# A change to a kernel

A Trainium2 kernel in raw Bass for eight cores. Each change is traced through the code before it is run; then its result is given, and at the end why.

## The inputs

From the reference program:

~~~python
D_MODEL = 2048
BATCH = 8
SEQ = 2048
DEPTH = 1
N_META = 16
D_RNN = D_MODEL
N_RNN_BLOCKS = 8
RNN_BLOCK = D_RNN // N_RNN_BLOCKS
CONV_WIDTH = 4
LRU_C = 8.0
LRU_MIN_RAD = 0.9
LRU_MAX_RAD = 0.999
HEAD_DIM = 64
N_Q_HEADS = D_MODEL // HEAD_DIM
N_KV_HEADS = N_Q_HEADS // 8
GROUP = N_Q_HEADS // N_KV_HEADS
D_ATTN = N_Q_HEADS * HEAD_DIM
D_KV = N_KV_HEADS * HEAD_DIM
WINDOW = 128
BLOCK = 128
ROPE_THETA = 10000.0
NEG_INF = -1e30
N_BRANCHES = 2
LN_EPS = 1e-5
DEEPNORM_ALPHA = (2.0 * DEPTH) ** 0.25
DEEPNORM_BETA = (8.0 * DEPTH) ** -0.25
OFF_GR = D_RNN
OFF_Q = 2 * D_RNN
OFF_K = OFF_Q + D_ATTN
OFF_V = OFF_K + D_KV
OFF_GA = OFF_V + D_KV
OFF_G = OFF_GA + D_ATTN
D_IN = OFF_G + N_BRANCHES * D_MODEL
kernel_name = "hybrid_rglru_swa_sink_gated_merge"
def setup_inputs(seed: int = 0) -> dict:
    key = jax.random.key(seed)
    ks = jax.random.split(key, 24)
    f32 = jnp.float32
    nrm = lambda k, shape, scale: jax.random.normal(k, shape, f32) * scale
    u = jax.random.uniform(ks[12], (DEPTH, D_RNN), f32, LRU_MIN_RAD, LRU_MAX_RAD)
    s_rad = u ** (1.0 / LRU_C)
    lru_lambda = jnp.log(s_rad) - jnp.log1p(-s_rad)
    return {
        "x": jax.random.normal(ks[0], (BATCH, SEQ, D_MODEL), f32),
        "meta_tokens": nrm(ks[1], (N_META, D_MODEL), 1.0),
        "ln_emb_g": 1.0 + nrm(ks[2], (D_MODEL,), 0.01),
        "ln_emb_b": nrm(ks[3], (D_MODEL,), 0.01),
        "w_in": nrm(ks[4], (DEPTH, D_MODEL, D_IN), D_MODEL ** -0.5),
        "b_in": nrm(ks[5], (DEPTH, D_IN), 0.01),
        "conv_w": nrm(ks[6], (DEPTH, CONV_WIDTH, D_RNN), CONV_WIDTH ** -0.5),
        "conv_b": nrm(ks[7], (DEPTH, D_RNN), 0.01),
        "w_ra": nrm(ks[8], (DEPTH, N_RNN_BLOCKS, RNN_BLOCK, RNN_BLOCK), RNN_BLOCK ** -0.5),
        "b_ra": nrm(ks[9], (DEPTH, D_RNN), 0.01),
        "w_ri": nrm(ks[10], (DEPTH, N_RNN_BLOCKS, RNN_BLOCK, RNN_BLOCK), RNN_BLOCK ** -0.5),
        "b_ri": nrm(ks[11], (DEPTH, D_RNN), 0.01),
        "lru_lambda": lru_lambda,
        "sinks": nrm(ks[13], (DEPTH, N_Q_HEADS), 0.5),
        "w_rnn_out": nrm(ks[14], (DEPTH, D_RNN, D_MODEL), D_RNN ** -0.5 * DEEPNORM_BETA),
        "w_attn_out": nrm(ks[15], (DEPTH, D_ATTN, D_MODEL), D_ATTN ** -0.5 * DEEPNORM_BETA),
        "w_o": nrm(ks[16], (DEPTH, D_MODEL, D_MODEL), D_MODEL ** -0.5 * DEEPNORM_BETA),
        "b_o": nrm(ks[17], (DEPTH, D_MODEL), 0.01),
        "ln_g": 1.0 + nrm(ks[18], (DEPTH, D_MODEL), 0.01),
        "ln_b": nrm(ks[19], (DEPTH, D_MODEL), 0.01),
    }
~~~

## The kernel

This version passes the check below.

~~~python
import contextlib
import numpy as np
import ml_dtypes
import concourse.bass as bass
import concourse.mybir as mybir
from concourse.bass_utils import run_bass_kernel_spmd
F32 = mybir.dt.float32
BF16 = mybir.dt.bfloat16
AF = mybir.ActivationFunctionType
ALU = mybir.AluOpType
D = 2048
SEQ = 2048
NMETA = 16
NT = 1024
OFF_GR, OFF_Q, OFF_K, OFF_V, OFF_GA, OFF_G = 2048, 4096, 6144, 6400, 6656, 8704
D_IN = 12800
LN_EPS = 1e-5
ALPHA = 2.0 ** 0.25
ENGS = ("pe", "act", "dve", "pool", "sp")
SBUF_BYTES = 229376
RING = 4
class Space:
    def __init__(self, nbytes):
        self.n = nbytes // 4
        self.wsem = np.full((4, self.n), -1, np.int16)
        self.wval = np.zeros((4, self.n), np.int32)
        self.rd = {}
    def reader(self, s):
        if s not in self.rd:
            self.rd[s] = np.zeros((4, self.n), np.int32)
        return self.rd[s]
class Prog:
    def __init__(self, nc):
        self.nc = nc
        self.q = {e: [] for e in ENGS}
        self.cnt = {e: 0 for e in ENGS}
        self.seen = {e: {} for e in ENGS}
        self.ids = {}
        self.names = []
        self.total = {}
        self.space = {"S": Space(SBUF_BYTES), "P": Space(16384)}
        self.base = {}
        self.cache = {}
        self.keyw = {}
        self.keyr = {}
        for e in ENGS:
            self.sem(e)
    def sem(self, name):
        if name not in self.ids:
            self.ids[name] = len(self.names)
            self.names.append(name)
        return self.ids[name]
    def place(self, name, space, off):
        self.base[name] = (space, off)
    def runs(self, ap):
        t = ap.tensor.name
        key = (t, ap.offset, ap.ap, ap.dtype)
        if key in self.cache:
            return self.cache[key]
        space, base = self.base[t]
        esz = 2 if ap.dtype == BF16 else 4
        dims = [tuple(d) for d in ap.ap]
        row = dims[0][0]
        p0, off = ap.offset // row, ap.offset % row
        q0, q1 = p0 // 32, (p0 + dims[0][1] - 1) // 32 + 1
        free = [(s, c) for s, c in dims[1:] if s != 0 and c > 1]
        size = 1
        while free and free[-1][0] == size:
            size *= free.pop()[1]
        starts = [off]
        for s, c in free:
            starts = [x + s * i for x in starts for i in range(c)]
        out = []
        for x in starts:
            out.append(((base + x * esz) // 4, (base + (x + size) * esz + 3) // 4))
        r = (space, slice(q0, q1), out)
        self.cache[key] = r
        return r
    def need(self, eng, s, v, waits):
        if v <= 0 or (s == self.ids["pe"] and eng == "pe"):
            return
        if self.seen[eng].get(s, 0) >= v:
            return
        waits[s] = max(waits.get(s, 0), v)
    def deps(self, eng, reads, writes, keys_r=(), keys_w=()):
        waits = {}
        for ap in list(reads) + list(writes):
            space, qs, rr = self.runs(ap)
            sp = self.space[space]
            for a, b in rr:
                sem = sp.wsem[qs, a:b]
                lo, hi = int(sem.min()), int(sem.max())
                if hi < 0:
                    continue
                val = sp.wval[qs, a:b]
                if lo == hi:
                    self.need(eng, lo, int(val.max()), waits)
                else:
                    for s in np.unique(sem):
                        if s >= 0:
                            self.need(eng, int(s), int(val[sem == s].max()), waits)
        for ap in writes:
            space, qs, rr = self.runs(ap)
            for s, arr in self.space[space].rd.items():
                for a, b in rr:
                    self.need(eng, s, int(arr[qs, a:b].max()), waits)
        for k in keys_r:
            for s, v in self.keyw.get(k, {}).items():
                self.need(eng, s, v, waits)
        for k in keys_w:
            for src in (self.keyw, self.keyr):
                for s, v in src.get(k, {}).items():
                    self.need(eng, s, v, waits)
        for s, v in waits.items():
            self.seen[eng][s] = v
            self.q[eng].append(("wait", s, v))
    def commit(self, s, v, reads, writes, keys_r=(), keys_w=()):
        for ap in reads:
            space, qs, rr = self.runs(ap)
            arr = self.space[space].reader(s)
            for a, b in rr:
                arr[qs, a:b] = v
        for ap in writes:
            space, qs, rr = self.runs(ap)
            sp = self.space[space]
            for a, b in rr:
                sp.wsem[qs, a:b] = s
                sp.wval[qs, a:b] = v
                for arr in sp.rd.values():
                    arr[qs, a:b] = 0
        for k in keys_r:
            self.keyr.setdefault(k, {})[s] = v
        for k in keys_w:
            self.keyw[k] = {s: v}
            self.keyr[k] = {}
    def op(self, eng, fn, reads=(), writes=(), signal=True):
        self.deps(eng, reads, writes)
        s = self.ids[eng]
        self.commit(s, self.cnt[eng] + 1, reads, writes)
        if signal:
            self.cnt[eng] += 1
            self.q[eng].append(("op", fn, s, 1))
        else:
            self.q[eng].append(("op", fn, None, 0))
    def raw(self, eng, fn):
        self.q[eng].append(("op", fn, None, 0))
    def dma(self, queue, sem, parts):
        s = self.sem(sem)
        if self.total.get(s, 0) > 0:
            w = {}
            self.need(queue, s, self.total[s], w)
            for k, v in w.items():
                self.seen[queue][k] = v
                self.q[queue].append(("wait", k, v))
        for fn, r, w, kr, kw in parts:
            self.deps(queue, r, w, kr, kw)
            self.q[queue].append(("op", fn, s, 16))
        self.total[s] = self.total.get(s, 0) + 16 * len(parts)
        for fn, r, w, kr, kw in parts:
            self.commit(s, self.total[s], r, w, kr, kw)
    def finish(self):
        for e in ENGS:
            waits = {}
            for o in ENGS:
                if o != e:
                    self.need(e, self.ids[o], self.cnt[o], waits)
            for s, v in self.total.items():
                self.need(e, s, v, waits)
            for s, v in waits.items():
                self.q[e].append(("wait", s, v))
    def emit(self):
        nc = self.nc
        with contextlib.ExitStack() as st:
            sems = [st.enter_context(nc.semaphore("sem_" + n)) for n in self.names]
            block = st.enter_context(nc.Block())
            def replay(e, name):
                for item in self.q[name]:
                    if item[0] == "wait":
                        e.wait_ge(sems[item[1]], item[2])
                    else:
                        _, fn, s, inc = item
                        ins = fn(e)
                        if s is not None:
                            ins.then_inc(sems[s], inc)
            @block.tensor
            def _(e):
                replay(e, "pe")
            @block.scalar
            def _(e):
                replay(e, "act")
            @block.vector
            def _(e):
                replay(e, "dve")
            @block.gpsimd
            def _(e):
                replay(e, "pool")
            @block.sync
            def _(e):
                replay(e, "sp")
BASE, END = 20608, 229368
def build_program():
    nc = bass.Bass("TRN2", target_bir_lowering=False)
    P = Prog(nc)
    def din(name, shape, dt=F32):
        return nc.dram_tensor(name, list(shape), dt, kind="ExternalInput").ap()
    x_d = din("x", [SEQ, D])
    meta_d = din("meta", [NMETA, D])
    w_in_d = din("w_in", [98, 128, 16, 128])
    w_v_d = din("w_v", [128, 16, 256])
    w_g_d = din("w_g", [8, 128, 2, 2, 256])
    w_rnn_d = din("w_rnn_out", [16, 128, 16, 128])
    w_att_d = din("w_attn_out", [16, 128, 16, 128])
    w_o_d = din("w_o", [4, 128, 16, 512])
    cst_d = din("cst", [128, 516])
    ge_d = din("ge_bc", [128, D])
    be_d = din("be_bc", [128, D])
    bo_d = din("bo_bc", [128, D])
    lg_d = din("lg_bc", [128, D])
    lb_d = din("lb_bc", [128, D])
    cos_d = din("cos_t", [128, NMETA + SEQ])
    sin_d = din("sin_t", [128, NMETA + SEQ])
    sink_d = din("sink_rows", [8, 512])
    cb_d = din("cst_b", [128, 384 + 512], BF16)
    out_d = nc.dram_tensor("out", [SEQ, D], F32, kind="ExternalOutput").ap()
    r_d = nc.dram_tensor("r_s", [SEQ, D], F32, kind="Internal").ap()
    ht_d = nc.dram_tensor("ht_s", [128, 16, NT], BF16, kind="Internal").ap()
    sbuf_t = nc.alloc_sbuf_tensor_at("s_all", [128, (END - BASE) // 4], F32, offset=BASE)
    sbuf = sbuf_t[:]
    P.place(sbuf.tensor.name, "S", BASE)
    def sb(name, shape, dt, off):
        n = int(np.prod(shape)) * (2 if dt == BF16 else 4)
        assert BASE <= off and off + n <= END and off % 32 == 0, (name, off, n, END - off - n)
        w0, cnt = (off - BASE) // 4, int(np.prod(shape))
        v = sbuf[:, w0:w0 + (n + 3) // 4]
        if dt == BF16:
            v = v.bitcast(BF16)
        v = v[:, 0:cnt]
        if len(shape) == 2:
            v = v.rearrange("p (a b) -> p a b", a=shape[0])
        elif len(shape) == 3:
            v = v.rearrange("p (a b c) -> p a b c", a=shape[0], b=shape[1])
        return v
    top = [BASE]
    def bump(name, shape, dt):
        n = int(np.prod(shape)) * (2 if dt == BF16 else 4)
        t = sb(name, shape, dt, top[0])
        top[0] += (n + 31) // 32 * 32
        return t
    cst = bump("cst", [516], F32)
    cstb = bump("cstb", [896], BF16)
    bin_c, convw, convb = cst[:, 0:100], cst[:, 100:164], cst[:, 164:180]
    hbra, hbri, lam, bv_bc = cst[:, 180:196], cst[:, 196:212], cst[:, 212:228], cst[:, 228:484]
    identb, mask_c, mask_p = cstb[:, 0:128], cstb[:, 128:256], cstb[:, 256:384]
    ON = cstb[:, 384:896].rearrange("p (a b) -> p a b", a=8)
    hbin_c = bump("hbin", [100], F32)
    cl, hcl = bump("cl", [16], F32), bump("hcl", [16], F32)
    eps_t, one_t = bump("eps", [1], F32), bump("one", [1], F32)
    ones = bump("ones", [64], BF16)
    halo = bump("halo", [16, 3], F32)
    hlast = bump("hlast", [16], F32)
    mv_all = bump("mv", [17, 2], F32)
    rs_all = bump("rs", [17], F32)
    stats = [bump(f"stats{i}", [4, 6], F32) for i in range(2)]
    sums = [bump(f"sums{i}", [4, 2], F32) for i in range(3)]
    sred = [bump(f"sred{i}", [2, 2], F32) for i in range(2)]
    smean = [bump(f"smean{i}", [4], F32) for i in range(2)]
    KTP = bump("ktp", [4, 128], BF16)
    VtP = bump("vtp", [4, 64], BF16)
    KM = bump("km", [4, 48], BF16)
    VM = bump("vm", [4, 2, 64], BF16)
    PM = [bump(f"pm{i}", [512], BF16) for i in range(2)]
    ring0 = top[0]
    wz = [bump(f"wz{i}", [16, 128], BF16) for i in range(4)]
    wv2 = [sb(f"wv{i}", [16, 256], BF16, ring0 + 8192 * i) for i in range(2)]
    wg = [bump(f"wg{i}", [2, 2, 256], BF16) for i in range(2)]
    stg = sb("stg", [16, 128], BF16, top[0] - 4096)
    HT0 = top[0]
    OG0 = HT0 + 33280
    AT0 = OG0 + 32768
    MX0 = AT0 + 32768
    F0 = MX0 + 32768
    F_BYTES = (END - F0) // 32 * 32
    FE = F0 + F_BYTES
    regs = [HT0, OG0]
    HT = [sb("ht0", [16, NMETA + NT], BF16, HT0), sb("ht1", [16, NT], BF16, OG0)]
    OG = [sb("og0", [16, NT], BF16, OG0), sb("og1", [16, NT], BF16, HT0)]
    AT = sb("at", [16, NT], BF16, AT0)
    MX = sb("mx", [16, NT], BF16, MX0)
    xb = [sb(f"xb{i}", [D], F32, AT0 + 8192 * i) for i in range(4)]
    Gt, Bt = sb("gt", [D], F32, OG0), sb("bt", [D], F32, OG0 + 8192)
    h16 = [sb(f"h16{i}", [D], BF16, OG0 + 16384 + 4096 * i) for i in range(3)]
    Qg = [sb("qg0", [4, NT], BF16, MX0), sb("qg1", [4, NT], BF16, MX0 + 24576)]
    cosT = sb("cos", [NMETA + NT], F32, MX0 + 8192)
    sinT = sb("sin", [NMETA + NT], F32, MX0 + 8192 + 4160)
    ab = [sb(f"ab{i}", [2, 512], BF16, MX0 + 16512 + 2048 * i) for i in range(2)]
    hTm = sb("htm", [16, 48], BF16, MX0 + 16512 + 4096)
    rt = [sb(f"rt{i}", [512], F32, F0 + 2048 * i) for i in range(4)]
    gz = [sb(f"gz{i}", [512], F32, F0 + 8192 + 4096 * i) for i in range(2)]
    gs = [sb(f"gs{i}", [512], F32, F0 + 8192 + 4096 * i + 2048) for i in range(2)]
    wv_f = sb("wvf", [16, 256], BF16, F0 + 8192)
    KT = sb("kt", [4, NT], BF16, F0 + 20800)
    Vt = sb("vt", [8, 4, 64], BF16, F0 + 28992)
    PT = [[sb(f"pt{i}{j}", [2, 512], BF16, F0 + 33088 + 4096 * i + 2048 * j) for j in range(2)] for i in range(2)]
    lt = sb("lt", [512], F32, F0 + 41280)
    ogt = sb("ogt", [512], F32, F0 + 16384)
    WX = NMETA + NT
    xr = sb("xr", [2, 3 + WX], F32, MX0)
    xc = sb("xc", [2, WX], F32, MX0 + 8352)
    xcb = sb("xcb", [2, WX], BF16, MX0 + 16672)
    s1b = [sb(f"s1{i}", [512], F32, MX0 + 20832 + 2048 * i) for i in range(2)]
    tr = [sb("tr0", [WX], F32, MX0 + 24928), sb("tr1", [WX], F32, F0)]
    ti = [sb(f"ti{i}", [WX], F32, F0 + 4160 * (1 + i)) for i in range(2)]
    a2 = sb("a2", [2, WX], F32, F0 + 4160 * 3)
    tA, tB = sb("ta", [NT], F32, FE - 8192), sb("tb", [NT], F32, FE - 4096)
    G2, B2 = sb("g2", [D], F32, F0), sb("b2", [D], F32, F0 + 8192)
    xj = [sb(f"xj{i}", [D], F32, F0 + 16384 + 8192 * i) for i in range(2)]
    hj = sb("hj", [D], BF16, F0 + 32768)
    wo01 = sb("wo01", [2, 16, 512], BF16, F0)
    wo23 = [sb(f"wo23{i}", [2, 16, 512], BF16, regs[i]) for i in range(2)]
    jk = [sb(f"jk{i}", [512], BF16, F0 + 32768 + 1024 * i) for i in range(2)]
    ry = [sb(f"ry{i}", [D], F32, AT0 + 8192 * i) for i in range(3)]
    LG, LB = sb("lg", [D], F32, AT0 + 24576), sb("lb", [D], F32, FE - 8192)
    BK = []
    for i in range(8):
        t = nc.alloc_psum_tensor(f"ps{i}", [128, 512], F32)
        P.place(t[:].tensor.name, "P", 2048 * i)
        BK.append(t[:])
    SETS = {"exp_and_others": (AF.Exp, AF.Tanh), "sqrt_and_others": (AF.Sqrt,), "natural_log_exp_and_others": (AF.Exp, AF.Ln)}
    loaded = [""]
    def table(name):
        if loaded[0] != name:
            loaded[0] = name
            P.raw("act", lambda e: e.preload_act_table_set(name))
    def act(out, in_, func, scale=None, bias=None, accum=None):
        kw = {}
        if func not in (AF.Identity, AF.Square) and func not in SETS.get(loaded[0], ()):
            table([n for n, fs in SETS.items() if func in fs][0])
        rd, wr = [in_], [out]
        if scale is not None:
            kw["scale"] = scale
            if not isinstance(scale, float):
                rd.append(scale)
        if bias is not None:
            kw["bias"] = bias
            rd.append(bias)
        if accum is not None:
            kw["accum_out"] = accum
            wr.append(accum)
        P.op("act", lambda e: e.activation(out=out, in_=in_, func=func, **kw), rd, wr)
    def tt(out, a, b, op):
        P.op("dve", lambda e: e.tensor_tensor(out=out, in0=a, in1=b, op=op), [a, b], [out])
    def ts(out, a, s1, s2, op0, op1=None):
        rd = [a] + [s for s in (s1, s2) if s is not None and not isinstance(s, float)]
        if op1 is None:
            P.op("dve", lambda e: e.tensor_scalar(out=out, in0=a, scalar1=s1, scalar2=None, op0=op0), rd, [out])
        else:
            P.op("dve", lambda e: e.tensor_scalar(out=out, in0=a, scalar1=s1, scalar2=s2, op0=op0, op1=op1), rd, [out])
    def stt(out, a, s, b, op0, op1):
        rd = [a, b] + ([] if isinstance(s, float) else [s])
        P.op("dve", lambda e: e.scalar_tensor_tensor(out=out, in0=a, scalar=s, in1=b, op0=op0, op1=op1), rd, [out])
    def copy(out, a):
        P.op("dve", lambda e: e.tensor_copy(out=out, in_=a), [a], [out])
    def recip(out, a):
        P.op("dve", lambda e: e.reciprocal(out=out, in_=a), [a], [out])
    def memset(out, v):
        P.op("dve", lambda e: e.memset(out, v), [], [out])
    def mm(out, lhsT, rhs, start, stop):
        P.op("pe", lambda e: e.matmul(out, lhsT=lhsT, rhs=rhs, start=start, stop=stop), [lhsT, rhs], [out], signal=stop)
    dctr = [0]
    def rsem():
        dctr[0] += 1
        return f"d{dctr[0] % 12}"
    def load(queue, sem, dst, src, kr=()):
        P.dma(queue, sem, [(lambda e: e.dma_start(out=dst, in_=src), [], [dst], kr, ())])
    def store(queue, sem, dst, src, kw=()):
        P.dma(queue, sem, [(lambda e: e.dma_start(out=dst, in_=src), [src], [], (), kw)])
    zpool = [[0, 1, 2]]
    zctr = [0]
    def next_z():
        zctr[0] += 1
        return BK[zpool[0][zctr[0] % len(zpool[0])]]
    sctr = [0]
    def next_s():
        sctr[0] += 1
        return BK[3 + sctr[0] % 3]
    wctr = [0]
    def wtile(src):
        i = wctr[0] % RING
        wctr[0] += 1
        load("pool", f"w{i}", wz[i][:], src)
        return wz[i]
    def wvtile():
        i = wctr[0] % RING
        assert i % 2 == 0
        wctr[0] += 2
        load("pool", f"w{i}", wv2[i // 2][:], w_v_d)
        return wv2[i // 2]
    TQ, TK, TGA, TGR, TMG = 32, 48, 50, 16, 66
    ONE_T = one_t[:]
    def sums_to_rstd(mean, var, rs):
        act(rs, var, AF.Sqrt, bias=eps_t[0:rs.ap[0][1], :])
        recip(rs, rs)
    def norm_stats(x, n, slot, st):
        for j in range(4):
            P.op("dve", lambda e, j=j: e.bn_stats(out=st[0:n, j, :], in_=x[0:n, j * 512:(j + 1) * 512]), [x[0:n, j * 512:(j + 1) * 512]], [st[0:n, j, :]])
        mvv = mv_all[0:n, slot, :]
        P.op("dve", lambda e: e.bn_aggr(out=mvv, in_=st[0:n].rearrange("p a b -> p (a b)")), [st[0:n]], [mvv])
        sums_to_rstd(mv_all[0:n, slot, 0:1], mv_all[0:n, slot, 1:2], rs_all[0:n, slot:slot + 1])
    def norm_h(x, n, slot, g, b, dst):
        stt(x[0:n, :], x[0:n, :], mv_all[0:n, slot, 0:1], g[0:n, :], ALU.subtract, ALU.mult)
        stt(dst[0:n, :], x[0:n, :], rs_all[0:n, slot:slot + 1], b[0:n, :], ALU.mult, ALU.add)
    def tr_group(bank, h, kc0, nk, n):
        v = bank.bitcast(BF16)
        for j in range(nk):
            o, s = v[:, j * n:(j + 1) * n], h[0:n, (kc0 + j) * 128:(kc0 + j + 1) * 128]
            idn = identb[0:n, 0:n]
            P.op("pe", lambda e, o=o, s=s, idn=idn: e.transpose(out=o, in_=s, identity=idn), [s, idn], [o], signal=(j == nk - 1))
        return v[:, 0:nk * n].rearrange("p (a b) -> p a b", a=nk)
    def do_pass(ps):
        OFF = NMETA if ps == 0 else 0
        hT, og = HT[ps], OG[ps]
        W = OFF + NT
        chunks = [(OFF, 512), (OFF + 512, 512)]
        chunks_m = ([(0, NMETA)] if ps == 0 else []) + chunks
        def z_mm(zb, w, cs, n, src=None):
            s = hT if src is None else src
            for kc in range(16):
                mm(zb[:, 0:n], w[:, kc, :], s[:, kc, cs:cs + n], kc == 0, kc == 15)
        att_q = []
        budget = [0.0]
        rate = [1.0]
        def pump():
            budget[0] += rate[0]
            while budget[0] >= 1.0:
                budget[0] -= 1.0
                if att_q:
                    att_q.pop(0)()
        abctr = [0]
        def rope(zA, zB, bA, bB, cs, n):
            i = abctr[0] % 2
            abctr[0] += 1
            d = ab[i]
            c, s = cosT[:, cs:cs + n], sinT[:, cs:cs + n]
            t1, t2, t3, t4 = [r[:, 0:n] for r in rt]
            stt(t1, zA[:, 0:n], bA, c, ALU.add, ALU.mult)
            stt(t4, zA[:, 0:n], bA, s, ALU.add, ALU.mult)
            stt(t2, zB[:, 0:n], bB, s, ALU.add, ALU.mult)
            stt(t3, zB[:, 0:n], bB, c, ALU.add, ALU.mult)
            tt(d[:, 0, 0:n], t1, t2, ALU.subtract)
            tt(d[:, 1, 0:n], t3, t4, ALU.add)
            return d
        def move(pairs):
            P.dma("sp", rsem(), [(lambda e, o=o, s=s: e.dma_start(out=o, in_=s), [s], [o], (), ()) for o, s in pairs])
        def k_out(d, cs, n):
            prs = []
            for kh in range(4):
                for A in range(2):
                    for half in range(2):
                        r0 = half * 64 + A * 32
                        src = d[kh * 32:kh * 32 + 32, A, 0:n]
                        if n == NMETA:
                            prs.append((KM[r0:r0 + 32, kh, half * 32:half * 32 + NMETA], src))
                        else:
                            prs.append((KT[r0:r0 + 32, kh, cs - OFF:cs - OFF + n], src))
            move(prs)
        def q_out(d, kh, p, cs, n):
            prs = []
            for hh in range(4):
                for A in range(2):
                    r0 = (hh % 2) * 64 + A * 32
                    prs.append((Qg[kh % 2][r0:r0 + 32, 2 * p + hh // 2, cs - OFF:cs - OFF + n], d[hh * 32:hh * 32 + 32, A, 0:n]))
            move(prs)
        def pair_chunk(wA, wB, cs, n, tA_, out):
            zA = next_z()
            z_mm(zA, wA, cs, n)
            pump()
            zB = next_z()
            z_mm(zB, wB, cs, n)
            pump()
            out(rope(zA, zB, bin_c[:, tA_:tA_ + 1], bin_c[:, tA_ + 1:tA_ + 2], cs, n), cs, n)
        def q_pair(kh, p):
            t0 = TQ + 4 * kh + 2 * p
            wA, wB = wtile(w_in_d[t0]), wtile(w_in_d[t0 + 1])
            def chunk(ci):
                cs, n = chunks[ci]
                pair_chunk(wA, wB, cs, n, t0, lambda d, cs, n: q_out(d, kh, p, cs, n))
            return chunk
        def k_tiles():
            wA, wB = wtile(w_in_d[TK]), wtile(w_in_d[TK + 1])
            def chunk(cs, n):
                pair_chunk(wA, wB, cs, n, TK, k_out)
            return chunk
        def v_block(wv, b):
            zb = next_z()
            for kc in range(16):
                mm(zb[:, 0:256], hT[:, kc, OFF + b * 128:OFF + b * 128 + 128], wv[:, kc, :], kc == 0, kc == 15)
            tt(Vt[:, b, :, :], zb[:, 0:256].rearrange("p (a b) -> p a b", a=4), bv_bc.rearrange("p (a b) -> p a b", a=4), ALU.add)
        def v_meta(wv):
            zb = next_z()
            for kc in range(16):
                mm(zb[0:48, 0:256], hTm[:, kc, :], wv[:, kc, :], kc == 0, kc == 15)
            for half in range(2):
                r0 = half * 32
                tt(VM[r0:r0 + 16, :, half, :], zb[r0:r0 + 16, 0:256].rearrange("p (a b) -> p a b", a=4), bv_bc[r0:r0 + 16].rearrange("p (a b) -> p a b", a=4), ALU.add)
        p0 = 0 if ps == 0 else NMETA + NT
        def rope_tables():
            load("sp", "cos", cosT[:, 0:W], cos_d[:, p0:p0 + W])
            load("sp", "sin", sinT[:, 0:W], sin_d[:, p0:p0 + W])
        zpool[0] = [0, 1, 2]
        if ps == 0:
            blocks = [(meta_d, NMETA, 0, 16)] + [(x_d[b * 128:b * 128 + 128, :], 128, NMETA + b * 128, b) for b in range(8)]
            def ld_x(bi):
                src, n, col0, slot = blocks[bi]
                load("sp", f"x{bi % 4}", xb[bi % 4][0:n, :], src)
            ld_x(0)
            load("sp", "cstb", cstb[:], cb_d)
            ld_x(1)
            load("sp", "gt", Gt[:], ge_d)
            load("sp", "bt", Bt[:], be_d)
            ld_x(2)
            ld_x(3)
            load("sp", "cst", cst[:], cst_d)
            memset(eps_t[:], LN_EPS)
            memset(one_t[:], 1.0)
            wv = wv_f
            load("pool", "wvf", wv, w_v_d)
            def stage_a(bi):
                src, n, col0, slot = blocks[bi]
                x = xb[bi % 4]
                norm_stats(x, n, slot, stats[bi % 2])
                norm_h(x, n, slot, Gt, Bt, h16[bi % 3])
                if bi + 4 < 9:
                    ld_x(bi + 4)
            def stage_b(bi):
                src, n, col0, slot = blocks[bi]
                if bi == 0:
                    v = tr_group(BK[3], h16[0], 0, 16, n)
                    act(hT[:, :, 0:n], v, AF.Identity)
                    memset(hTm[:], 0.0)
                    copy(hTm[:, :, 0:16], hT[:, :, 0:16])
                    copy(hTm[:, :, 32:48], hT[:, :, 0:16])
                    return
                for g in range(2):
                    v = tr_group(next_s(), h16[bi % 3], 8 * g, 8, n)
                    act(hT[:, 8 * g:8 * g + 8, col0:col0 + n], v, AF.Identity)
            def setup():
                rope_tables()
                memset(ones[:], 1.0)
                memset(halo[:], 0.0)
                memset(hlast[:], 0.0)
                memset(VM[:], 0.0)
                memset(KM[:], 0.0)
                memset(PM[0][:], 0.0)
                memset(PM[1][:], 0.0)
                ts(hbin_c[:], bin_c, 0.5, None, ALU.mult)
                ts(hbra, hbra, 0.5, None, ALU.mult)
                ts(hbri, hbri, 0.5, None, ALU.mult)
            stage_a(0)
            stage_a(1)
            kt = None
            for bi in range(9):
                if bi + 2 < 9:
                    stage_a(bi + 2)
                stage_b(bi)
                if bi == 1:
                    setup()
                    v_meta(wv)
                if bi >= 2:
                    v_block(wv, bi - 2)
                if bi == 2:
                    kt = k_tiles()
                if bi == 5:
                    kt(0, NMETA)
                    kt(*chunks[0])
                if bi == 6:
                    qc = q_pair(0, 0)
                    qc(0)
            v_block(wv, 7)
            table("natural_log_exp_and_others")
            for i in range(2):
                load("sp", f"sk{i}", lt[64:72, :], sink_d)
                act(PM[i][64:72, :], lt[64:72, :], AF.Exp)
            act(cl[:], lam, AF.Exp, scale=-1.0)
            act(cl[:], cl[:], AF.Ln, bias=ONE_T)
            ts(hcl[:], cl[:], -4.0, None, ALU.mult)
            ts(cl[:], cl[:], -8.0, None, ALU.mult)
            kt(*chunks[1])
            qc(1)
            for kh in range(4):
                copy(KTP[:, kh, :], KT[:, kh, NT - 128:NT])
            copy(VtP[:], Vt[:, 7, :, :])
            qc = q_pair(0, 1)
            qc(0)
            qc(1)
        else:
            rope_tables()
            table("natural_log_exp_and_others")
            kt = k_tiles()
            kt(*chunks[0])
            kt(*chunks[1])
            for p in range(2):
                qc = q_pair(0, p)
                qc(0)
                qc(1)
            wv = wvtile()
            for b in range(8):
                v_block(wv, b)
        def scores(kh, n, which):
            q = Qg[kh % 2]
            q0 = n * 128
            if which == 0:
                ks, msk = KT[:, kh, q0:q0 + 128], mask_c
            else:
                ks, msk = (KT[:, kh, q0 - 128:q0] if n > 0 else KTP[:, kh, :]), mask_p
            pt = PT[n % 2][which]
            bks = []
            for half in range(2):
                r0 = half * 64
                b = next_s()
                bks.append(b)
                mm(b.rearrange("p (a b) -> p a b", a=4), ks[r0:r0 + 64, :], q[r0:r0 + 64, :, q0:q0 + 128], True, True)
            for half in range(2):
                act(pt[:, half, :], bks[half], AF.Exp, scale=0.125)
            v = pt[:].rearrange("p h (a b) -> p (h a) b", a=4)
            m = msk.unsqueeze(1).broadcast_to([128, 8, 128])
            P.op("dve", lambda e: e.tensor_tensor(out=v, in0=v, in1=m, op=ALU.mult), [pt[:], msk], [pt[:]])
        def meta_scores(kh, n):
            b = next_s()
            mm(b[0:48, :].rearrange("p (a b) -> p a b", a=4), KM[:, kh, :], Qg[kh % 2][:, :, n * 128:n * 128 + 128], True, True)
            act(PM[n % 2][0:48, :], b[0:48, :], AF.Exp, scale=0.125)
        def weighted(kh, n):
            ob, db = BK[6], BK[7]
            first = ps == 0 and n == 0
            ptc, ptp = PT[n % 2]
            pm = PM[n % 2]
            vc = Vt[:, n, kh, :]
            vp = Vt[:, n - 1, kh, :] if n > 0 else VtP[:, kh, :]
            for bank, wh in ((db, 1), (ob, 0)):
                seqs = []
                for half in range(2):
                    s = [(ones[:] if wh else vc, ptc[:, half, :])]
                    if not first:
                        s.append((ones[:] if wh else vp, ptp[:, half, :]))
                    s.append((ON[0:72, 2 * kh + half, :] if wh else VM[0:72, kh, half, :], pm[0:72, :]))
                    seqs.append(s)
                ns = len(seqs[0])
                for si in range(ns):
                    for half in range(2):
                        r0 = half * 64
                        mm(bank[r0:r0 + 64, :], seqs[half][si][0], seqs[half][si][1], si == 0, si == ns - 1)
            act(lt[:], db, AF.Ln)
            act(lt[:], lt[:], AF.Exp, scale=-1.0)
            q0 = n * 128
            dst = og[:, 4 * kh:4 * kh + 4, q0:q0 + 128]
            v4 = lambda a: a.rearrange("p (a b) -> p a b", a=4)
            if kh == 0:
                tt(dst, v4(ob), v4(lt[:]), ALU.mult)
            else:
                tt(ogt[:], ob, lt[:], ALU.mult)
                tt(dst, v4(ogt[:]), dst, ALU.mult)
        def att_items(kh):
            def ev(n):
                scores(kh, n, 0)
                meta_scores(kh, n)
            def od(n):
                if n < 8 and not (ps == 0 and n == 0):
                    scores(kh, n, 1)
                if n > 0:
                    weighted(kh, n - 1)
            items = []
            for n in range(9):
                if n < 8:
                    items.append(lambda n=n: ev(n))
                items.append(lambda n=n: od(n))
            return items
        gctr = [0]
        def ga_tile(j, late):
            w = wtile(w_in_d[TGA + j])
            for cs, n in chunks:
                zb = next_z()
                z_mm(zb, w, cs, n)
                pump()
                i = gctr[0] % 2
                gctr[0] += 1
                z, s = gz[i][:], gs[i][:]
                ts(z, zb, bin_c[:, TGA + j:TGA + j + 1], -80.0, ALU.add, ALU.max)
                act(s, z, AF.Exp, scale=-1.0)
                act(s, s, AF.Ln, bias=ONE_T)
                act(s, s, AF.Exp, scale=-1.0)
                dst = og[:, j, cs - OFF:cs - OFF + n]
                if late:
                    tt(s, z, s, ALU.mult)
                    tt(dst, s, dst, ALU.mult)
                else:
                    tt(dst, z, s, ALU.mult)
        rate[0] = 17.0 / 16.0
        for kh in range(3):
            att_q.extend(att_items(kh))
            budget[0] = 0.0
            qk = q_pair(kh + 1, 0)
            qk(0)
            qk(1)
            ga_tile(4 * kh + 4, False)
            ga_tile(4 * kh + 5, False)
            qk = q_pair(kh + 1, 1)
            qk(0)
            qk(1)
            ga_tile(4 * kh + 6, False)
            ga_tile(4 * kh + 7, False)
            while att_q:
                att_q.pop(0)()
        att_q.extend(att_items(3))
        rate[0] = 17.0 / 11.0
        for j in range(4):
            ga_tile(j, True)
        def xr_tile(ft):
            f2 = ft % 2
            copy(xr[:, f2, 0:3], halo[:, ft, :])
            w = wtile(w_in_d[ft])
            for cs, n in chunks_m:
                zb = next_z()
                z_mm(zb, w, cs, n)
                pump()
                act(xr[:, f2, 3 + cs:3 + cs + n], zb[:, 0:n], AF.Identity, bias=bin_c[:, ft:ft + 1])
        def conv(ft):
            f2 = ft % 2
            o = xc[:, f2, 0:W]
            ts(o, xr[:, f2, 3:3 + W], convw[:, 4 * ft:4 * ft + 1], convb[:, ft:ft + 1], ALU.mult, ALU.add)
            for k in range(1, 4):
                stt(o, xr[:, f2, 3 - k:3 - k + W], convw[:, 4 * ft + k:4 * ft + k + 1], o, ALU.mult, ALU.add)
            copy(halo[:, ft, :], xr[:, f2, W:W + 3])
            copy(xcb[:, f2, 0:W], o)
        def gates(nb):
            g = wg[nb % 2]
            for f2 in range(2):
                ft = 2 * nb + f2
                for gi, (dst, hb) in enumerate(((tr[f2], hbra), (ti[f2], hbri))):
                    for cs, n in chunks_m:
                        b = next_s()
                        for kc in range(2):
                            mm(b[:, 0:n], g[:, gi, kc, f2 * 128:f2 * 128 + 128], xcb[:, kc, cs:cs + n], kc == 0, kc == 1)
                        act(dst[:, cs:cs + n], b[:, 0:n], AF.Tanh, scale=0.5, bias=hb[:, ft:ft + 1])
        def decay(nb):
            for f2 in range(2):
                ft = 2 * nb + f2
                u = ti[f2][:, 0:W]
                stt(u, u, 1.0, xc[:, f2, 0:W], ALU.add, ALU.mult)
                t = tr[f2][:, 0:W]
                act(a2[:, f2, 0:W], t, AF.Exp, scale=cl[:, ft:ft + 1], bias=cl[:, ft:ft + 1])
                act(t, t, AF.Exp, scale=hcl[:, ft:ft + 1], bias=hcl[:, ft:ft + 1])
        def roots():
            act(a2[:, :, 0:W], a2[:, :, 0:W], AF.Sqrt, scale=-1.0, bias=ONE_T)
            if ps == 0:
                memset(a2[:, :, 0:1], 1.0)
        def scan(ft):
            f2 = ft % 2
            u, a, x = ti[f2][:, 0:W], tr[f2][:, 0:W], a2[:, f2, 0:W]
            stt(u, u, 0.25, x, ALU.mult, ALU.mult)
            h0 = hlast[:, ft:ft + 1]
            P.op("dve", lambda e: e.tensor_tensor_scan(out=u, data0=a, data1=u, initial=h0, op0=ALU.mult, op1=ALU.add), [u, a, h0], [u])
            copy(h0, u[:, W - 1:W])
        s1ctr = [0]
        def gr_tile(ft):
            f2 = ft % 2
            w = wtile(w_in_d[TGR + ft])
            for cs, n in chunks:
                zb = next_z()
                z_mm(zb, w, cs, n)
                s = s1b[s1ctr[0] % 2][:]
                s1ctr[0] += 1
                act(s, zb, AF.Tanh, scale=0.5, bias=hbin_c[:, TGR + ft:TGR + ft + 1])
                stt(s, s, 1.0, ti[f2][:, cs:cs + n], ALU.add, ALU.mult)
                stt(AT[:, ft, cs - OFF:cs - OFF + n], zb, bin_c[:, TGR + ft:TGR + ft + 1], s, ALU.add, ALU.mult)
        def load_wg(nb):
            load("pool", f"wg{nb % 2}", wg[nb % 2][:], w_g_d[nb])
        load_wg(0)
        xr_tile(0)
        xr_tile(1)
        while att_q:
            att_q.pop(0)()
        conv(0)
        conv(1)
        zpool[0] = [0, 1, 2, 6, 7]
        gates(0)
        for nb in range(1, 8):
            decay(nb - 1)
            xr_tile(2 * nb)
            roots()
            conv(2 * nb)
            scan(2 * nb - 2)
            scan(2 * nb - 1)
            xr_tile(2 * nb + 1)
            conv(2 * nb + 1)
            load_wg(nb)
            gr_tile(2 * nb - 2)
            gr_tile(2 * nb - 1)
            gates(nb)
        decay(7)
        TB_ = [6, 7]
        zpool[0] = [0, 1, 2, 6, 7]
        def mg_tile(c, dst, t):
            w = wtile(w_in_d[t])
            for cs, n in chunks:
                zb = next_z()
                z_mm(zb, w, cs, n)
                act(dst[:, cs - OFF:cs - OFF + n], zb, AF.Tanh, scale=0.5, bias=hbin_c[:, t:t + 1])
        def y_tile(c, w_d, src, dst, last):
            w = wtile(w_d[c])
            for t0 in (0, 512):
                zb = next_z()
                z_mm(zb, w, t0, 512, src)
                d = dst[:, t0:t0 + 512]
                stt(d, d, 1.0, zb, ALU.add, ALU.mult)
                if last:
                    tt(MX[:, c, t0:t0 + 512], tA[:, t0:t0 + 512], tB[:, t0:t0 + 512], ALU.add)
        jobs = []
        jctr = [0]
        def gb_res():
            load("sp", "gt", G2[:], ge_d)
            load("sp", "bt", B2[:], be_d)
            load("sp", "xj0", xj[0][:], bo_d)
            ts(G2[:], G2[:], ALPHA, None, ALU.mult)
            stt(B2[:], B2[:], ALPHA, xj[0][:], ALU.mult, ALU.add)
        def gb_emb():
            load("sp", "gt", G2[:], ge_d)
            load("sp", "bt", B2[:], be_d)
        def res_job(k, b):
            def pre():
                load("sp", f"xj{k % 2}", xj[k % 2][:], x_d[b * 128:b * 128 + 128, :])
            def run():
                x = xj[k % 2]
                stt(x[:], x[:], mv_all[:, b, 0:1], G2[:], ALU.subtract, ALU.mult)
                stt(x[:], x[:], rs_all[:, b:b + 1], B2[:], ALU.mult, ALU.add)
                store("sp", f"xs{k % 2}", r_d[b * 128:b * 128 + 128, :], x[:], kw=[f"r{b}"])
            return pre, run, None
        def emb_job(k, b):
            def pre():
                load("sp", f"xj{k % 2}", xj[k % 2][:], x_d[b * 128:b * 128 + 128, :])
            def run():
                x = xj[k % 2]
                norm_stats(x, 128, b, stats[k % 2])
                norm_h(x, 128, b, G2, B2, hj)
            def post():
                for g in range(2):
                    v = tr_group(BK[6 + g], hj, 8 * g, 8, 128)
                    act(stg[:, 8 * g:8 * g + 8, :], v, AF.Identity)
                store("sp", "hts", ht_d[:, :, (b - 8) * 128:(b - 7) * 128], stg[:], kw=[f"ht{b - 8}"])
            return pre, run, post
        res = [res_job(k, 8 * ps + k) for k in range(8)]
        emb = [emb_job(k, 8 + k) for k in range(8)] if ps == 0 else []
        def side(step):
            s = step - 2
            if s == 0:
                gb_res()
                res[0][0]()
                res[1][0]()
            if 1 <= s <= 8:
                res[s - 1][1]()
                if s + 1 < 8:
                    res[s + 1][0]()
            if ps == 0:
                if s == 8:
                    gb_emb()
                    emb[0][0]()
                    emb[1][0]()
                if 11 <= s <= 18:
                    emb[s - 11][2]()
                if 10 <= s <= 17:
                    emb[s - 10][1]()
                    if s - 8 < 8:
                        emb[s - 8][0]()
            w0 = 20 if ps == 0 else 12
            if w0 <= s < w0 + 8:
                i = s - w0
                cg, q = i // 4, i % 4
                load("pool", f"wo{i % 4}", wo01[:, cg, 4 * q:4 * q + 4, :], w_o_d[cg, :, 4 * q:4 * q + 4, :])
        def merge_c(c):
            if c > 0:
                mg_tile(c, tA, TMG + c)
                mg_tile(c, tB, TMG + 16 + c)
            side(2 * c)
            y_tile(c, w_att_d, og, tB, False)
            side(2 * c + 1)
            y_tile(c, w_rnn_d, AT, tA, True)
        mg_tile(0, tA, TMG)
        roots()
        scan(14)
        scan(15)
        mg_tile(0, tB, TMG + 16)
        gr_tile(14)
        gr_tile(15)
        zpool[0] = [0, 1, 2, 3, 4, 5]
        for c in range(16):
            merge_c(c)
        zpool[0] = [0, 1, 2, 3, 4, 5, 6, 7]
        wb = wo23[ps]
        for i in range(8):
            cg, q = i // 4, i % 4
            load("pool", f"wp{i % 4}", wb[:, cg, 4 * q:4 * q + 4, :], w_o_d[2 + cg, :, 4 * q:4 * q + 4, :])
        def ld_r(tb):
            b = 8 * ps + tb
            load("sp", f"ry{tb % 3}", ry[tb % 3][:], r_d[b * 128:b * 128 + 128, :], kr=[f"r{b}"])
        def out_mm(tb, cg):
            zb = next_z()
            w = wo01[:, cg] if cg < 2 else wb[:, cg - 2]
            for kc in range(16):
                mm(zb, MX[:, kc, tb * 128:tb * 128 + 128], w[:, kc, :], kc == 0, kc == 15)
            y = ry[tb % 3][:, cg * 512:cg * 512 + 512]
            stt(y, zb, 0.5, y, ALU.mult, ALU.add)
            s = sums[tb % 3]
            act(jk[0], y, AF.Identity, accum=s[:, cg, 0:1])
            act(jk[1], y, AF.Square, accum=s[:, cg, 1:2])
        def finalize(tb):
            s, r, m = sums[tb % 3], sred[tb % 2], smean[tb % 2]
            y = ry[tb % 3]
            tt(r[:], s[:, 0:2, :], s[:, 2:4, :], ALU.add)
            tt(m[:, 0:2], r[:, 0, :], r[:, 1, :], ALU.add)
            ts(m[:, 0:2], m[:, 0:2], 1.0 / D, None, ALU.mult)
            tt(m[:, 2:3], m[:, 0:1], m[:, 0:1], ALU.mult)
            tt(m[:, 1:2], m[:, 1:2], m[:, 2:3], ALU.subtract)
            sums_to_rstd(None, m[:, 1:2], m[:, 3:4])
            stt(y[:], y[:], m[:, 0:1], LG[:], ALU.subtract, ALU.mult)
            stt(y[:], y[:], m[:, 3:4], LB[:], ALU.mult, ALU.add)
            b = 8 * ps + tb
            store("sp", f"out{tb % 3}", out_d[b * 128:b * 128 + 128, :], y[:])
            if tb + 3 < 8:
                ld_r(tb + 3)
        for tb in range(3):
            ld_r(tb)
        load("sp", "gt", LG[:], lg_d)
        load("sp", "bt", LB[:], lb_d)
        for tb in range(3):
            out_mm(tb, 0)
            out_mm(tb, 1)
        for tb in range(3):
            out_mm(tb, 2)
            out_mm(tb, 3)
            finalize(tb)
            if ps == 0 and tb == 0:
                for q in range(4):
                    load("sp", f"hq{q}", HT[1][:, 4 * q:4 * q + 4, :], ht_d[:, 4 * q:4 * q + 4, :], kr=[f"ht{b}" for b in range(8)])
        for tb in range(3, 8):
            for cg in range(4):
                out_mm(tb, cg)
            finalize(tb)
    do_pass(0)
    do_pass(1)
    P.finish()
    P.emit()
    return nc
def _host_layout(inp):
    f = np.float32
    x = np.ascontiguousarray(inp["x"], dtype=f)
    cols = lambda v: np.asarray(v, f).reshape(-1, 128).T
    bc = lambda v: np.ascontiguousarray(np.broadcast_to(np.asarray(v, f).reshape(1, -1), (128, np.asarray(v).size)))
    b_in = np.asarray(inp["b_in"], f)[0]
    w_in = np.asarray(inp["w_in"], f)[0]
    order = list(range(0, OFF_Q))
    for kh in range(4):
        for p in range(2):
            for A in range(2):
                for hh in range(4):
                    c0 = OFF_Q + (8 * kh + 4 * p + hh) * 64 + 32 * A
                    order += list(range(c0, c0 + 32))
    for A in range(2):
        for kh in range(4):
            c0 = OFF_K + kh * 64 + 32 * A
            order += list(range(c0, c0 + 32))
    order += list(range(OFF_GA, D_IN))
    order = np.array(order)
    tiles = lambda w: np.ascontiguousarray(w.reshape(16, 128, -1, 128).transpose(2, 1, 0, 3))
    bins = np.zeros((128, 100), f)
    bins[:, 0:98] = cols(b_in[order])
    conv_w = np.asarray(inp["conv_w"], f)[0]
    convw = conv_w.reshape(4, 16, 128).transpose(2, 1, 0).reshape(128, 64)
    sinks = np.asarray(inp["sinks"], f)[0]
    sink_rows = np.zeros((8, 512), f)
    for kh in range(4):
        for half in range(2):
            for i in range(4):
                sink_rows[kh * 2 + half, i * 128:(i + 1) * 128] = sinks[8 * kh + 2 * i + half]
    s = np.arange(128)[:, None]
    q = np.arange(128)[None, :]
    on = np.zeros((128, 8, 64), f)
    for v in range(8):
        r0 = (v % 2) * 32
        on[r0:r0 + 16, v, :] = 1.0
        on[64 + v, v, :] = 1.0
    cst_b = np.concatenate([np.eye(128, dtype=f), (s <= q).astype(f), (s > q).astype(f), on.reshape(128, 512)], axis=1)
    half = 32
    inv = (10000.0 ** (-np.arange(half, dtype=f) / half)).astype(f)
    pos = np.arange(NMETA + SEQ, dtype=f)
    ang = (pos[None, :] * inv[:, None]).astype(f)
    cst = np.zeros((128, 516), f)
    cst[:, 0:100] = bins
    cst[:, 100:164] = convw
    cst[:, 164:180] = cols(inp["conv_b"][0])
    cst[:, 180:196] = cols(inp["b_ra"][0])
    cst[:, 196:212] = cols(inp["b_ri"][0])
    cst[:, 212:228] = cols(inp["lru_lambda"][0])
    cst[:, 228:484] = b_in[OFF_V:OFF_V + 256][None, :]
    wr = np.asarray(inp["w_ra"], f)[0].reshape(8, 2, 128, 256).transpose(0, 2, 1, 3)
    wi = np.asarray(inp["w_ri"], f)[0].reshape(8, 2, 128, 256).transpose(0, 2, 1, 3)
    common = {
        "meta": np.ascontiguousarray(inp["meta_tokens"], dtype=f),
        "w_in": tiles(w_in[:, order]),
        "w_v": np.ascontiguousarray(w_in[:, OFF_V:OFF_V + 256].reshape(16, 128, 256).transpose(1, 0, 2)),
        "w_g": np.ascontiguousarray(np.stack([wr, wi], axis=2)),
        "w_rnn_out": tiles(np.asarray(inp["w_rnn_out"], f)[0]),
        "w_attn_out": tiles(np.asarray(inp["w_attn_out"], f)[0]),
        "w_o": np.ascontiguousarray(np.asarray(inp["w_o"], f)[0].reshape(16, 128, 4, 512).transpose(2, 1, 0, 3)),
        "cst": cst,
        "ge_bc": bc(inp["ln_emb_g"]),
        "be_bc": bc(inp["ln_emb_b"]),
        "bo_bc": bc(inp["b_o"][0]),
        "lg_bc": bc(inp["ln_g"][0]),
        "lb_bc": bc(inp["ln_b"][0]),
        "cos_t": np.ascontiguousarray(np.tile(np.cos(ang).astype(f), (4, 1))),
        "sin_t": np.ascontiguousarray(np.tile(np.sin(ang).astype(f), (4, 1))),
        "sink_rows": sink_rows,
        "cst_b": np.ascontiguousarray(cst_b.astype(ml_dtypes.bfloat16)),
    }
    maps = []
    for b in range(8):
        m = dict(common)
        m["x"] = np.ascontiguousarray(x[b])
        maps.append(m)
    return maps
def kernel(**inputs):
    nc = build_program()
    maps = _host_layout(inputs)
    res = run_bass_kernel_spmd(nc, maps, core_ids=list(range(8)))
    out = np.stack([np.asarray(r["out"], dtype=np.float32) for r in res.results], axis=0)
    return out
~~~

## The check

Each version is built for the chip and then run in the instruction-level simulator with its race detector on. The run must end, and the outputs must be finite and agree with the reference within bounds. A version can fail by a data race, a semaphore race, a deadlock, NaN or inf, wrong values, a read of memory that it has not written, or a refusal by the build. The simulator fills memory that was never written with NaN and refuses most reads of bytes that still belong to an earlier tile. The race detector takes semaphore waits and drains, with what follows from them, as order. Queue order serves between TensorE's matmuls and transposes, except in the row-tile case below; on another engine it does not order a compute instruction's write after an earlier compute instruction's read, whatever the distance. It also counts as data races, when nothing orders them, two engines on one PSUM bank and 32-partition quadrant, reads included; two matmuls from different row tiles of one tiling mode into one bank and quadrant; and two Pool instructions in which different Q7 cores both read or both write the same 16 partitions, the cores being counted from each operand's start partition. A wait on an engine's compute instruction covers its earlier compute instructions. Most reads of SBUF or PSUM bytes last written under another tensor's name are refused, padding included.

## Change 1, to the kernel above

~~~diff
--- before.py
+++ after.py
@@ -212,6 +212,7 @@
     w_att_d = din("w_attn_out", [16, 128, 16, 128])
     w_o_d = din("w_o", [4, 128, 16, 512])
     cst_d = din("cst", [128, 516])
+    cln_d = din("cst_ln", [128, 160])
     ge_d = din("ge_bc", [128, D])
     be_d = din("be_bc", [128, D])
     bo_d = din("bo_bc", [128, D])
@@ -248,6 +249,8 @@
         return t
     cst = bump("cst", [516], F32)
     cstb = bump("cstb", [896], BF16)
+    cln = bump("cln", [160], F32)
+    identf, ge_c, be_c = cln[:, 0:128], cln[:, 128:144], cln[:, 144:160]
     bin_c, convw, convb = cst[:, 0:100], cst[:, 100:164], cst[:, 164:180]
     hbra, hbri, lam, bv_bc = cst[:, 180:196], cst[:, 196:212], cst[:, 212:228], cst[:, 228:484]
     identb, mask_c, mask_p = cstb[:, 0:128], cstb[:, 128:256], cstb[:, 256:384]
@@ -287,8 +290,7 @@
     AT = sb("at", [16, NT], BF16, AT0)
     MX = sb("mx", [16, NT], BF16, MX0)
     xb = [sb(f"xb{i}", [D], F32, AT0 + 8192 * i) for i in range(4)]
-    Gt, Bt = sb("gt", [D], F32, OG0), sb("bt", [D], F32, OG0 + 8192)
-    h16 = [sb(f"h16{i}", [D], BF16, OG0 + 16384 + 4096 * i) for i in range(3)]
+    xn = [sb(f"xn{i}", [D], F32, OG0 + 8192 * i) for i in range(3)]
     Qg = [sb("qg0", [4, NT], BF16, MX0), sb("qg1", [4, NT], BF16, MX0 + 24576)]
     cosT = sb("cos", [NMETA + NT], F32, MX0 + 8192)
     sinT = sb("sin", [NMETA + NT], F32, MX0 + 8192 + 4160)
@@ -503,9 +505,9 @@
                 r0 = half * 32
                 tt(VM[r0:r0 + 16, :, half, :], zb[r0:r0 + 16, 0:256].rearrange("p (a b) -> p a b", a=4), bv_bc[r0:r0 + 16].rearrange("p (a b) -> p a b", a=4), ALU.add)
         p0 = 0 if ps == 0 else NMETA + NT
-        def rope_tables():
-            load("sp", "cos", cosT[:, 0:W], cos_d[:, p0:p0 + W])
-            load("sp", "sin", sinT[:, 0:W], sin_d[:, p0:p0 + W])
+        def rope_tables(queue):
+            load(queue, "cos", cosT[:, 0:W], cos_d[:, p0:p0 + W])
+            load(queue, "sin", sinT[:, 0:W], sin_d[:, p0:p0 + W])
         zpool[0] = [0, 1, 2]
         if ps == 0:
             blocks = [(meta_d, NMETA, 0, 16)] + [(x_d[b * 128:b * 128 + 128, :], 128, NMETA + b * 128, b) for b in range(8)]
@@ -513,12 +515,11 @@
                 src, n, col0, slot = blocks[bi]
                 load("sp", f"x{bi % 4}", xb[bi % 4][0:n, :], src)
             ld_x(0)
-            load("sp", "cstb", cstb[:], cb_d)
+            load("sp", "cln", cln, cln_d)
             ld_x(1)
-            load("sp", "gt", Gt[:], ge_d)
-            load("sp", "bt", Bt[:], be_d)
             ld_x(2)
             ld_x(3)
+            load("sp", "cstb", cstb[:], cb_d)
             load("sp", "cst", cst[:], cst_d)
             memset(eps_t[:], LN_EPS)
             memset(one_t[:], 1.0)
@@ -528,23 +529,31 @@
                 src, n, col0, slot = blocks[bi]
                 x = xb[bi % 4]
                 norm_stats(x, n, slot, stats[bi % 2])
-                norm_h(x, n, slot, Gt, Bt, h16[bi % 3])
+                ts(xn[bi % 3][0:n, :], x[0:n, :], mv_all[0:n, slot, 0:1], rs_all[0:n, slot:slot + 1], ALU.subtract, ALU.mult)
                 if bi + 4 < 9:
                     ld_x(bi + 4)
             def stage_b(bi):
                 src, n, col0, slot = blocks[bi]
+                h = xn[bi % 3]
+                for g in range(4):
+                    bank = next_s()
+                    for j in range(4):
+                        kc = 4 * g + j
+                        o, i_ = bank[:, j * 128:j * 128 + n], h[0:n, kc * 128:kc * 128 + 128]
+                        P.op("pe", lambda e, o=o, i_=i_: e.transpose(out=o, in_=i_, identity=identf[0:n, 0:n]), [i_, identf[0:n, 0:n]], [o], signal=(j == 3))
+                    for j in range(4):
+                        kc = 4 * g + j
+                        o, i_ = hT[:, kc, col0:col0 + n], bank[:, j * 128:j * 128 + n]
+                        if g < 3:
+                            act(o, i_, AF.Identity, scale=ge_c[:, kc:kc + 1], bias=be_c[:, kc:kc + 1])
+                        else:
+                            ts(o, i_, ge_c[:, kc:kc + 1], be_c[:, kc:kc + 1], ALU.mult, ALU.add)
                 if bi == 0:
-                    v = tr_group(BK[3], h16[0], 0, 16, n)
-                    act(hT[:, :, 0:n], v, AF.Identity)
                     memset(hTm[:], 0.0)
                     copy(hTm[:, :, 0:16], hT[:, :, 0:16])
                     copy(hTm[:, :, 32:48], hT[:, :, 0:16])
-                    return
-                for g in range(2):
-                    v = tr_group(next_s(), h16[bi % 3], 8 * g, 8, n)
-                    act(hT[:, 8 * g:8 * g + 8, col0:col0 + n], v, AF.Identity)
             def setup():
-                rope_tables()
+                rope_tables("sp")
                 memset(ones[:], 1.0)
                 memset(halo[:], 0.0)
                 memset(hlast[:], 0.0)
@@ -593,9 +602,9 @@
             qc(0)
             qc(1)
         else:
-            rope_tables()
             table("natural_log_exp_and_others")
             kt = k_tiles()
+            rope_tables("pool")
             kt(*chunks[0])
             kt(*chunks[1])
             for p in range(2):
@@ -1010,6 +1019,7 @@
         "w_attn_out": tiles(np.asarray(inp["w_attn_out"], f)[0]),
         "w_o": np.ascontiguousarray(np.asarray(inp["w_o"], f)[0].reshape(16, 128, 4, 512).transpose(2, 1, 0, 3)),
         "cst": cst,
+        "cst_ln": np.ascontiguousarray(np.concatenate([np.eye(128, dtype=f), cols(inp["ln_emb_g"]), cols(inp["ln_emb_b"])], axis=1)),
         "ge_bc": bc(inp["ln_emb_g"]),
         "be_bc": bc(inp["ln_emb_b"]),
         "bo_bc": bc(inp["b_o"][0]),
~~~

### Trace

1. The diff, hunk by hunk.
- New DRAM input `cln_d`, [128, 160] F32.
- New SBUF tile `cln` (640 B), split into `identf`, `ge_c`, `be_c`. Every later `bump`, and `HT0` to `F0`, moves up 640 B.
- `Gt`, `Bt`, `h16` are replaced by three F32 tiles `xn` at `OG0 + 8192 * i`.
- `rope_tables` takes a queue. Semaphores "cos" and "sin".
- New load on semaphore "cln". The `gt`/`bt` loads go, `cstb` loads later.
- `stage_a` writes `xn` with one `ts`.
- `stage_b`: four groups of four fp32 transposes into `next_s()` banks (3 to 5), read out per 128 columns by `act` (g < 3) or `ts` (g = 3).
- Pass 1: `rope_tables("pool")` follows `k_tiles()`.
- Host: `cst_ln`.

2. Does the F region still fit? It is bounded from both ends, so it is added up in bytes, each bump rounded to 32: cst 2080, cstb 1792, cln 640, hbin 416, cl and hcl 128, eps and one 64, ones 128, halo 192, hlast 64, mv 160, rs 96, stats 192, sums 96, sred 64, smean 64, KTP 1024, VtP 512, KM 384, VM 1024, PM 2048. The sum is 11168. wz adds 16384 and wg 4096, giving 31648.
HT0 = 20608 + 31648 = 52256. F0 = 52256 + 33280 + 3 × 32768 = 183840. END − F0 = 45528, so F_BYTES = 45504 (46144 before).
The highest tile placed from F0 is `lt`, ending at 41280 + 2048 = 43328, below 45504. The assert in `sb` holds.

3. Do the tiles placed from `FE` now overlap a live neighbour? `tA` and `LB` start at F0 + 45504 − 8192 = F0 + 37312. Below them, `hj` ends at F0 + 32768 + 4096 = 36864, `jk` at 34816, `wo01` at 32768, `a2` at 12480 + 8320 = 20800. The margin to `hj` is 448 B. `tA` overlaps `PT` and `lt` as address ranges, but `mg_tile` comes after `att_q` is drained and `deps` makes the write wait on those readers.

4. Are the `xn` slots safe? They cover OG0 to OG0 + 24576, inside the 32768 of `og`. The order is a(0), a(1), then a(bi+2) before b(bi). Trip 0: a(2) writes slot 2, b(0) reads slot 0. Trip 1: a(3) writes slot 0 and b(1) reads slot 1. Trip 6: a(8) writes slot 2, last read by b(5). The write in a(3) waits on the PE readers through `sp.rd`. Unsignalled transposes commit `cnt + 1`, which the j = 3 transpose of the same group signals. Rows 16 to 127 of `xn[0]` are unwritten at bi = 0, and the reads are `h[0:n, ...]` with n = 16. All views share the tensor name `s_all`. `og` is first written in `ga_tile`, through the same tracker.

5. Removed work. `norm_h` wrote `x` in place; now `ts` only reads `xb`, and `ld_x(bi + 4)` waits on the DVE reader value that `commit` records. `mv_all` and `rs_all` keep their writers in `norm_stats`; `need` skips same-engine waits for "pe" only, so the `ts` waits on `recip`. `identb` is first read in `emb_job`, long after `cstb`, and that read is tracked. "gt" and "bt" are now first used in `gb_res` with total 0.

6. Operands. The Trainium skill, PSUM — Partial Sum Buffer, states that a transpose writes its input dtype uncast, so F32 in, F32 identity and F32 bank agree. Four outputs of 128 columns fill 512 fp32, one bank. The same page allows four transposes packed in a bank because nothing accumulates. At bi = 0 the writes are columns j × 128 to j × 128 + 16 and the reads are the same slices. All transposes start at partition 0, one row tile. The g = 3 `ts` has one PSUM tensor input and two F32 pointer scalars in SBUF at partition 0.

7. Values. After the transpose, partition p of chunk kc is feature kc × 128 + p. `cols` gives `[p, kc] = v[kc*128 + p]`, so `scale * in + bias` is g × xn + b, equal to the old ((x − mean) × g) × rstd + b. `hTm` is copied after all 16 chunks of bi = 0 and waits on "act" for chunks 0 to 11 and "dve" for 12 to 15.

8. Can two engines meet on one bank? The tracker works by address within a bank, so partial slices need checking. With sctr = 0, bi = 0 uses banks 4, 5, 3, 4; bi = 1 uses 5, 3, 4, 5; bi = 2 uses 3, 4, 5, 3. In every block g = 3 reuses the bank of g = 0, and each group is read by one engine only.
Readers against writers: all four slices commit the same PE value, signalled by j = 3, so the first reader waits for all four transposes.

9. Writers against earlier readers, bi = 1, bank 5. Group g = 0 is read by four ACT instructions with counts a+1 to a+4, one per slice. In g = 3, transpose j = 0 writes columns 0:128 of bank 5. `deps` takes `arr[qs, a:b].max()` over those columns only, which is a+1. Could an earlier PE wait have covered more? Group g = 2 (bank 4) waited on the readers of bi = 0, g = 3, which are DVE. Group g = 1 (bank 3) waited on ACT reads of bi = 0, g = 2, all below a+1. So `seen["pe"]` for "act" is below a+1 and the wait is exactly a+1.

10. The PE therefore writes columns 0:128 of bank 5 while ACT instructions a+2 to a+4 may be reading columns 128:512, on all four quadrants. The same holds at bi = 0 in bank 4: the wait is for the first `act` only, since no PE wait on "act" precedes it. The old code had one `act` over the whole group, so one value covered the bank. The PSUM page states that a different address in the same bank and quadrant still collides, and the check counts such a pair as a data race. No wait orders this pair.

11. Pass 1 queue move. `dma` waits on `self.total[s]` (16) on the pool queue before reusing "cos" and "sin", and `deps` waits on the PE readers of `MX` under `cosT`. `rope` then waits for 32. One DMA is in flight per semaphore. Each semaphore was first incremented from the SP queue and now from the Pool queue; the Trainium skill does not say whether the two kinds may share one, and this comes far later than step 10.

12. Weighing. Space, slots, operands and values close. The unordered pair of step 10 follows from the emitted waits on every schedule and is met in `stage_b(0)`: transpose j = 0 of g = 3 against the `act` reads j = 1 to 3 of g = 0 in bank 4. The semaphore sharing of step 11 is only a possibility. The forecast is a PSUM bank conflict reported as a data race.

Verdict before the run: it fails with a data race (chance of passing: 6 in 100).

### Result

The version failed with a data race.

~~~text
PsumBankConflict: PSUM bank conflict (core 0): PE WRITE(ps4) and the earlier Activation READ(ps4) both use PSUM bank 4, partitions 0-31, and nothing orders them: the earlier instruction is Activation instruction #7 and engine PE is only synchronized with Activation instructions through #4.
Prior Instruction I-13239 : ACT Activation out=[dt.bfloat16@s_all_43_set+18944:[[104380, 128], [1, 16]]] in=[dt.float32@ps4_set+384:[[512, 128], [1, 16]], dt.float32@s_all_43_set+1115:[[52190, 128], [1, 1]], dt.float32@s_all_43_set+1099:[[52190, 128], [1, 1]], 0] func=ActivationFunctionType.Identity  update:S[sem_act]++1
Current Instruction I-62 :  PE Matmult out=[dt.float32@ps4_set:[[512, 128], [1, 16]]] in=[dt.float32@s_all_43_set+968:[[52190, 16], [1, 16]], dt.float32@s_all_43_set+17768:[[52190, 16], [1, 128]]] start_tensor_calc=True stop_tensor_calc=True is_transpose=True tile_size=(32, 128) tile_position=(0, 0) 
~~~

## Trying a fix

Steps 9 and 10 found this in `stage_b(0)`: Activation #7 is the fourth read of `ps4`, at column 384, while PE waits through #4 only. A repair must make the bank's next writer wait for all its reads; declaring `[bank]` does that at the writer.

~~~diff
--- before.py
+++ after.py
@@ -541,5 +541,5 @@
                         kc = 4 * g + j
                         o, i_ = bank[:, j * 128:j * 128 + n], h[0:n, kc * 128:kc * 128 + 128]
-                        P.op("pe", lambda e, o=o, i_=i_: e.transpose(out=o, in_=i_, identity=identf[0:n, 0:n]), [i_, identf[0:n, 0:n]], [o], signal=(j == 3))
+                        P.op("pe", lambda e, o=o, i_=i_: e.transpose(out=o, in_=i_, identity=identf[0:n, 0:n]), [i_, identf[0:n, 0:n]], [bank], signal=(j == 3))
                     for j in range(4):
                         kc = 4 * g + j
~~~

Transpose j = 0 now takes the maximum over all 512 columns, so in `stage_b(0)` it waits for Activation #7, and later blocks wait for the last `act` or `ts` of the bank. All waits point at earlier emitted work, so no deadlock should follow. Space and tensors are unchanged. What remains open is whatever the first fault hid, chiefly "cos" and "sin" being incremented from two queues. A pass is likely. Chance of passing: 83 in 100.

The patched version stopped with an error in the simulator.

~~~text
RuntimeError: Attempt to update semaphore #113 sem_cos in software dma but it must start at 0 and instead its value is 16
~~~

### A second try, on top of the first

The run shows no PSUM bank conflict any more; the first fault is gone and the one that step 11 held possible now shows. The message says that a software DMA may first use `sem_cos` only at 0, and finds 16. Pass 0 calls `rope_tables("sp")`, whose load on "cos" adds 16. Pass 1 calls `rope_tables("pool")`, a software DMA on the same name, still at 16. The queue argument set this off; "sin" has the same slip and likely would have stopped next. A repair can give the Pool loads semaphores that no SP load incremented. Naming them by queue does so and keeps the move to Pool. Elsewhere each DMA semaphore name stays on one queue.

~~~diff
--- before.py
+++ after.py
@@ -507,6 +507,6 @@
         p0 = 0 if ps == 0 else NMETA + NT
         def rope_tables(queue):
-            load(queue, "cos", cosT[:, 0:W], cos_d[:, p0:p0 + W])
-            load(queue, "sin", sinT[:, 0:W], sin_d[:, p0:p0 + W])
+            load(queue, f"cos_{queue}", cosT[:, 0:W], cos_d[:, p0:p0 + W])
+            load(queue, f"sin_{queue}", sinT[:, 0:W], sin_d[:, p0:p0 + W])
         zpool[0] = [0, 1, 2]
         if ps == 0:
~~~

In pass 1 `cos_pool` and `sin_pool` start at 0 and each takes one DMA, so the refusal goes. The wait on the old total falls away, but `deps` still orders the writes of `cosT` and `sinT` by bytes against the last writers and readers, and `rope` waits for 16 on the new names. Two semaphores are added. A later fault in pass 1 could still be hidden, which seems unlikely. Chance of passing: 90 in 100.

The patched version passed the check.

The run confirms that no PSUM bank conflict and no refused semaphore remains; the patched version was not run on a chip. Declaring `[bank]` cures the first fault: it adds the missing order and gives up only the overlap that the bank rule forbids. The semaphore names cure the second and keep the queue move. The cosine and sine renamings ran together, so neither is proven alone.

## Why change 1 failed

The deciding rule is the one that step 10 takes from the PSUM page: two engines on one bank and quadrant collide even at disjoint columns. In the original kernel one `act` read the whole `tr_group` view, so one wait covered every read of that bank. On a chip the hardware does not arbitrate: if the accesses overlap in time, it raises `PSUM_COLLISION` and the reader can get wrong data (not run).

The second fault has its own rule. The Trainium skill, DMA: Bandwidth & Descriptors, states that a DMA semaphore must be 0 at its first DMA use, and the simulator refuses a first software DMA on a semaphore that holds another queue's count. Before the change both passes loaded the tables from the SP queue, so no software DMA met a count left by an SP load.

The trace in hindsight. Steps 9 and 10 decided the first fault, and step 12 named the pair.

Step 11 raised the second fault and step 12 set it aside as only a possibility.

One false detail stands in step 4, that `og` is first written in `ga_tile`: the fourth `pump()` of `q_pair(1, 0)` pops `od(1)`, whose `weighted(0, 0)` writes `og` before the first `ga_tile`. That write goes through the same tracker, so the finding holds.

To carry over. When a change splits the read-out of a PSUM bank into column slices under a tracker that works by address, check that the next access to that bank and quadrant from another engine waits for every slice's reader and not only for the reader of its own columns. When a load moves to the Pool queue, check that its semaphore has no count left by another queue.
